# A change to a kernel

A Trainium2 kernel in raw Bass. Each change is traced through the code before it is run; then its result is given, and at the end why.

## The inputs

From the reference program:

~~~python
D_MODEL = 1024
BATCH = 1
SEQ = 512
DEPTH = 2
GRID_W = 64
CTX_LEN = 256
EPS = 1e-6
N_MOD = 6
F32 = jnp.float32
SSD_HEADS = 8
SSD_HEAD_DIM = 64
SSD_INNER = SSD_HEADS * SSD_HEAD_DIM
SSD_GROUPS = 2
SSD_STATE = 64
SSD_CONV_W = 3
SSD_CHUNK = 128
SSD_CONV_DIM = SSD_INNER + 2 * SSD_GROUPS * SSD_STATE
DIFF_HEADS = 4
DIFF_QK_DIM = 32
DIFF_V_DIM = 2 * DIFF_QK_DIM
DIFF_INNER = DIFF_HEADS * DIFF_V_DIM
MLA_HEADS = 4
MLA_Q_LORA = 192
MLA_KV_LORA = 128
MLA_NOPE = 64
MLA_ROPE = 32
MLA_V = 64
MLA_INNER = MLA_HEADS * MLA_V
MIX_WIDTH = SSD_INNER + DIFF_INNER + MLA_INNER
SSD_COLS = 2 * SSD_INNER + 2 * SSD_GROUPS * SSD_STATE + 2 * SSD_HEADS
DIFF_COLS = 3 * DIFF_HEADS * DIFF_V_DIM
MLA_COLS = MLA_Q_LORA + MLA_KV_LORA + MLA_ROPE
IN_COLS = SSD_COLS + DIFF_COLS + MLA_COLS
N_EXPERTS = 16
EC_CAPACITY = 2
EXPERT_FF = 1024
ROPE_BASE = 10000.0
Q_BLOCK = 128
kernel_name = 'hybrid_ssd_diffattn_mla_ecmoe_dit'
~~~

The reference program's inputs, by name, type and shape:

~~~text
x: float32 [1, 512, 1024]
c: float32 [1, 1024]
ctx: float32 [1, 256, 1024]
c_ctx: float32 [1024]
ada_w: float32 [2, 1024, 6144]
ada_b: float32 [2, 6144]
norm_mix_pre: float32 [2, 1024]
norm_mix_post: float32 [2, 1024]
norm_ffn_pre: float32 [2, 1024]
norm_ffn_post: float32 [2, 1024]
w_in: float32 [2, 1024, 2416]
ssd_conv_w: float32 [2, 3, 768]
ssd_conv_b: float32 [2, 768]
ssd_a_log: float32 [2, 2, 8]
ssd_dt_bias: float32 [2, 2, 8]
ssd_d: float32 [2, 8]
ssd_norm: float32 [2, 512]
diff_lam_q1: float32 [2, 32]
diff_lam_k1: float32 [2, 32]
diff_lam_q2: float32 [2, 32]
diff_lam_k2: float32 [2, 32]
diff_subln: float32 [2, 64]
mla_q_norm: float32 [2, 192]
mla_w_q_up: float32 [2, 192, 384]
mla_kv_norm: float32 [2, 128]
mla_w_kv_up: float32 [2, 128, 512]
w_out: float32 [2, 1024, 1024]
router_w: float32 [2, 1024, 16]
router_b: float32 [2, 16]
w_gate: float32 [2, 16, 1024, 1024]
w_up: float32 [2, 16, 1024, 1024]
w_down: float32 [2, 16, 1024, 1024]
~~~

## The kernel

This version passes the check below. Parts that the changes do not touch are left out, as marked.

~~~python
import itertools
import math
from contextlib import ExitStack
import numpy as np
import concourse.bass as bass
from concourse import mybir
ALU = mybir.AluOpType
ACT = mybir.ActivationFunctionType
F32 = mybir.dt.float32
U32 = mybir.dt.uint32
AX_X = mybir.AxisListType.X
AX_XY = mybir.AxisListType.XY
P = 128
D = 1024
KD = D // P
DEPTH = 2
CTX, SEQ, GRID_W = 256, 512, 64
# ... lines 18 to 21 left out
SH, SP, SG, SN = 8, 64, 2, 64
HPG = SH // SG
SI = SH * SP
CONV_T = (SI + 2 * SG * SN) // P
DH, DQ, DV = 4, 32, 64
MH, MQL, MKL, MN, MR, MV = 4, 192, 128, 64, 32, 64
MQK = MN + MR
# ... lines 29 to 34 left out
NE, FF = 16, 1024
CAP_L, CAP_C = 2 * SEQ // NE, 2 * CTX // NE
# ... lines 37 to 44 left out
SILU_AT = 6
K_ID, K_TRU, K_TRL, K_ROT, K_ONE = (i * P for i in range(5))
K_COS = 5 * P
K_SIN = K_COS + SEQ
K_EPS = K_SIN + SEQ
K_MAP = K_EPS + 1
K_TWO = K_MAP + 4
K_SEG = K_TWO + 8
K_GRP = K_SEG + 7
K_ROW = K_GRP + SG
K_SEL = K_ROW + 3
K_END = K_SEL + NE
R_ADAB, R_MPRE, R_FPRE, R_MPOST, R_FPOST = 0, 48, 56, 64, 72
R_CW, R_CB, R_QN, R_KVN, R_SN, R_SUB, R_C = 80, 98, 104, 106, 107, 111, 112
# ... lines 59 to 125 left out
    at, n = {}, 0
# ... lines 127 to 273 left out
    def filled(self, j, turn=0):
        return self.s_full[j % NSLOT], turn + (j // NSLOT + 1)
    def freed(self, j, turn=0):
        return self.s_free[j % NSLOT], turn + (j // NSLOT + 1)
    def empty(self, j, turn=0):
# ... lines 279 to 282 left out
    def next(self, sem, k=1):
        self.n[sem.name] = self.n.get(sem.name, 0) + k
        return sem, self.n[sem.name]
# ... lines 286 to 288 left out
def build(nc, T, out):
    JOB = JOBS
    with ExitStack() as ctx:
        def sb(name, cols, dt=F32):
            return ctx.enter_context(nc.sbuf_tensor(name, [P, cols], dt))
        def sem(name):
            return ctx.enter_context(nc.semaphore(name))
        ring = [sb(f"ring{i}", KD * BLK) for i in range(RING)]
        X = sb("resid", NT * D)
        K = sb("const", K_END)
# ... lines 299 to 311 left out
        small = sb("small", 488)
        dummy = sb("mark", 8)
        ssum, rstd = sb("ssum", 64), sb("rstd", 64)
# ... lines 315 to 318 left out
        A = sb("arena", arena_cols)
# ... lines 320 to 326 left out
        J = Slots(ps, [sem(f"ps_full{i}") for i in range(NSLOT)], [sem(f"ps_free{i}") for i in range(NSLOT)],
                  (s_load, 16 * N_FIRST))
        dve_step, act_step = sem("dve_step"), sem("act_step")
        dve_ph, act_ph, pool_ph = sem("dve_phase"), sem("act_phase"), sem("pool_phase")
        s_hsc, s_no = sem("context_rows_stored"), sem("row_numbers_loaded")
        S = {n: sem(n) for n in [
# ... lines 333 to 337 left out
            "cb_full", "cb_out", "seg_full_f", "seg_full_b", "seg_out_f", "seg_out_b", "z_full", "z_out", "z_ready",
            "y_full", "y_out", "rec_full", "rec_out", "gated", "dt_floor", "dt_log", "log_ready", "cb_dots", "x_ready", "coef_ready", "x_rstd", "ac_ready",
# ... lines 340 to 346 stand in the diff
        s_fzero, s_hst = sem("sum_rows_zeroed"), sem("rows_stored")
        got_lat, got_ctx = ([sem(f"got_{n}{i}") for i in range(2)] for n in ("lat", "ctx"))
        put_lat, put_ctx = sem("put_lat"), sem("put_ctx")
        def kc(c, n=P):
            return K[:, c:c + n]
        ident, ones, eps = kc(K_ID), kc(K_ONE), K[:, K_EPS:K_EPS + 1]
        def Xt(t):
            return X[:, t * D:(t + 1) * D]
        def ar(at, n):
            assert at + n <= arena_cols, (at, n)
            return A[:, at:at + n]
# ... lines 358 to 375 left out
        KH = [ar(a2 + (6 + h) * TOK, TOK) for h in range(DH)]
        QH = [X[:, h * TOK:(h + 1) * TOK] for h in range(DH)]
# ... lines 378 to 393 left out
        XB = view(xr(0, CONV_T * TOK), m=CONV_T)
# ... lines 395 to 416 left out
        rn, rn2 = ar(a1 + 10 * D, D), ar(a1 + 11 * D, D)
        htok = view(ar(0, NT * D), t=NT)
# ... lines 419 to 424 stand in the diff
        aT = [ar(b1 + i * 256, 256) for i in range(2)]
        aT_c = [ar(16704, 256), ar(15584, 256)]
        ex, idu, gv = ar(15360, 6 * NE), ar(15456, CAP_L), ar(15520, CAP_L)
        slotr = ar(15584, 6 * P)
        slots, rows, nearer_ = ar(16352, 6 * 48), ar(16640, 3 * NE), ar(16688, NE)
# ... lines 430 to 438 left out
        mod3 = mod[:, :].rearrange("p (m s) -> p m s", s=2)
        cA, cF, cGm, cGf = (coef[:, 16 * i:16 * i + 16].rearrange("p (k s) -> p k s", s=2) for i in range(4))
# ... lines 441 to 443 left out
        rows_hbm = nc.dram_tensor("normed_rows", (TOK, D), F32).ap()
# ... lines 445 to 448 left out
        y_l, got_l, xl, hT_l = ([ar(m0 + 1024 * n + i * 512, 512) for i in range(2)] for n in range(4))
        hid_l = ar(m0 + 4608, 512)
# ... lines 451 to 454 left out
        def sum_piece(px, n):
            i, p = divmod(n, 2 * (NT - CT))
            t, hf = divmod(p, 2)
            return (px[1][:, 0:512], px[2][:, 0:512], px[3][:, 512:1024])[n % 3], i, t, hf
        def expert_banks(l):
            return [J.tile(JOB[l, "lg"] + i) for i in range(NSLOT)]
# ... lines 461 to 467 stand in the diff
                      "a": ((0, 4, ar(0, 4096)),),
# ... lines 469 to 475 stand in the diff
        TURNS = [[len(earlier_blocks(l, n)) + 1 for n in range(6 * NE)] for l in range(DEPTH)]
        def expert_block(l, n):
            b, turn = HOMES[l][n], TURNS[l][n]
# ... lines 479 to 488 left out
        def small_loads(load, l, pack_to=None, rows_to=None, ups_to=None):
            pk = pack[:, l * P:(l + 1) * P]
            def rows(at, src, n):
# ... lines 492 to 530 left out
        def _(sp):
# ... lines 532 to 630 left out
            for t in range(CT, NT):
                sp.wait_ge(S["out_ready"], t - CT + 1)
                sp.dma_start(out[0, (t - CT) * P:(t - CT + 1) * P, :], Xt(t)).then_inc(s_out, 16)
            sp.wait_ge(s_out, 16 * (NT - CT))
        @block.gpsimd
        def _(pool):
# ... lines 637 to 639 left out
            pool.memset(small[:, :], 0.0).then_inc(s_zero, 1)
# ... lines 641 to 644 left out
                    pool.wait_ge(*g.next(s))
            halves_in, quarters_in = (rows_hbm.rearrange("t (a n) -> (t a) n", a=a) for a in (2, 4))
# ... lines 647 to 652 stand in the diff
                pool.indirect_dma_start(got_c[e % 2], None, quarters_in[0:4 * CTX, :], at_rows(e, NE)).then_inc(got_ctx[e % 2], 16)
            def add_context_rows(l, e):
# ... lines 655 to 669 left out
            for l in range(DEPTH):
# ... lines 671 to 720 left out
                for i, t in enumerate(q):
# ... lines 722 to 726 left out
                    if l == DEPTH - 1:
                        pool.wait_ge(S["x_ready"], 2 * (stored(l) - nq) + i + 1)
                        pool.dma_start(x_hbm[t * P:(t + 1) * P, :], Xt(t)).then_inc(s_xst, 16)
                    pool.wait_ge(S["xn_ready"], (l + 1) * NT + stored(l) - nq + i + 1)
                    pool.dma_start(rows_hbm[t * P:(t + 1) * P, :], htok[:, t - q[0], :])\
# ... lines 732 to 743 stand in the diff
                    if e >= 4 and l < DEPTH - 1:
                        add_context_rows(l, e - 4)
# ... lines 746 to 750 left out
                if l < DEPTH - 1:
                    pool.wait_ge(S["gu_lat"], NE * (l + 1))
# ... lines 753 to 767 left out
        def _(act):
# ... lines 769 to 798 left out
            def rows_out(l, part):
                j, dst = rows_job(l, part, 0), mrow[(3 * l + part) % 2][:, :]
                if j is None:
                    act.wait_ge(half_used, rows_signalled(l, part, 3))
                    act.activation(dst, J.tile(ada_job(l, part, 0))[:, 0:BLK], ACT.Copy).then_inc(S["mod_rows"], 1)
                else:
                    act.wait_ge(*J.filled(j))
                    act.activation(dst, J.tile(j)[:, 0:BLK], ACT.Copy).then_inc(*J.free(j))
            def columns_out(l, part):
                j = ada_job(l, part, 3)
                act.wait_ge(*J.filled(j))
                act.activation(mraw[:, 32 * part:32 * part + 32].rearrange("p (b c s) -> p b c s", b=4, s=2),
                               J.tile(j)[:, BLK:BLK + 32].rearrange("p (c b s) -> p b c s", c=4, s=2), ACT.Copy)\
                    .then_inc(*J.free(j))
            def residual_rstd(t0, t1):
                r = slice(56 + t0, 56 + t1)
                act.activation(rstd[:, r], ssum[:, r], ACT.Ln, bias=eps, scale=1.0 / D).then_inc(act_step, 1)
# ... lines 816 to 823 stand in the diff
                for b in range(2):
                    for c in (0, 64):
                        ins = act.activation(dsts[2 * m + b][c:c + 64, 0:CTX], src[64 * b:64 * b + 64, :], ACT.Copy, scale=scale)
                return ins
            def context_latents_out(l):
# ... lines 829 to 832 left out
                act.activation(MT[0][:, :, lc:MLA_COLS], two[:, :, lc:MLA_COLS], ACT.Copy).then_inc(*J.free(j))
# ... lines 834 to 856 left out
            for l in range(DEPTH):
# ... lines 858 to 868 left out
                for m in range(4):
                    j, scale = jb("qk") + m, DQ ** -0.5 if m < 2 else 1.0
# ... lines 871 to 913 left out
                    copy_out(PT_d[u % 2][:, 0:nk], J.tile(unit("turn", u))[:, 0:nk], unit("turn", u))
# ... lines 915 to 922 left out
                def turned_latents(i):
# ... lines 924 to 926 left out
                    for s, (dst, r0, r1, col) in enumerate(((cq0, 0, P, R_QN), (cq1, 0, MQL - P, R_QN + 1),
# ... lines 928 to 930 left out
                        ins = act.activation(dst[r0:r1, i * 256:i * 256 + 256].rearrange("p (b n) -> p b n", b=2),
                                             v4[r0:r1, :, s, :], ACT.Copy,
                                             scale=1.0 if col is None else pc[r0:r1, col:col + 1])
# ... lines 934 to 966 left out
                    copy_out(PT_m[u % 4][:, 0:nk], J.tile(pair("turn", u))[:, 0:nk], pair("turn", u))
# ... lines 968 to 992 left out
                for m in range(CONV_T):
# ... lines 994 to 996 left out
                    act.activation(XB[:, m, on], J.tile(j)[:, on], ACT.Identity, bias=pc[:, R_CB + m:R_CB + m + 1],
                                   scale=pc[:, R_CW + CONV_T + m:R_CW + CONV_T + m + 1]).then_inc(S["conv_mid"], 1)
# ... lines 999 to 1011 left out
                act.activation(CR, J.tile(jb("acT"))[:, 0:TOK], ACT.Identity, bias=K[:, K_SEG + 4:K_SEG + 5],
                               scale=K[:, K_SEG + 5:K_SEG + 6]).then_inc(*J.free(jb("acT")))
                act.wait_ge(*J.filled(jb("acT") + 1))
                act.activation(CL, J.tile(jb("acT") + 1)[:, 0:TOK], ACT.Identity, bias=K[:, K_SEG + 5:K_SEG + 6],
                               scale=K[:, K_SEG + 6:K_SEG + 7]).then_inc(*J.free(jb("acT") + 1))
# ... lines 1017 to 1024 left out
                def gate_squares(c):
# ... lines 1026 to 1031 left out
                    if completed(c, q):
                        at, n, each = norm_columns(completed(c, q))
# ... lines 1034 to 1081 left out
                act.activation(rbias[0:NE, :], J.tile(jb("rb"))[0:NE, 0:2], ACT.Copy).then_inc(*J.free(jb("rb")))
                act.wait_ge(*J.freed(jb("rb")))
                for s in range(2):
                    ins = act.activation(rdiag[0:NE, s * NE:(s + 1) * NE], K[0:NE, K_ID:K_ID + NE], ACT.Copy,
                                         scale=rbias[0:NE, s:s + 1])
                ins.then_inc(S["bias_spread"], 1)
                def tail(kind, i):
                    return tail_job(jb("tail"), nq, kind, i)
                def normed(i):
# ... lines 1091 to 1097 stand in the diff
                        .then_inc(*J.free(tail("turn", i)))
                copy_out(rrow, J.tile(jb("rb") + 1)[:, 0:2 * NE], jb("rb") + 1)
# ... lines 1100 to 1125 left out
                n0, px = l * NE, expert_banks(l)
                def hidden(e):
                    if ctx_on:
# ... lines 1129 to 1137 stand in the diff
                    act.wait_ge(S["down_lat"], n0 + e + 1)
                    if not ctx_on:
                        if e // 2 == LAST_PAIRS[1]:
                            act.wait_ge(S["lat_turned"], n0 + NE)
                        else:
                            act.wait_ge(S["sums_full"], 2 * (NT - CT) * (e // 2))
                        to = slice(CAP_L * (e % 2), CAP_L * (e % 2 + 1))
                        for hf in range(2):
                            r = slice(hf * CAP_L, (hf + 1) * CAP_L)
                            ins = act.activation(pair_rows[e // 2][to, hf * 512:(hf + 1) * 512], px[1][r, 512:1024], ACT.Copy,
                                                 scale=row_gate[r, e:e + 1])
                        ins.then_inc(S["y_lat"], 1)
                        return
                    if e >= 2:
                        act.wait_ge(put_lat, 16 * (n0 + e - 1))
                    act.activation(y_l[e % 2], px[1][:, 512:1024], ACT.Copy, scale=row_gate[:, e:e + 1]).then_inc(S["y_lat"], 1)
                for e in range(NE):
                    if not ctx_on and e == NE - 1:
                        weighted(e - 1)
                    hidden(e)
                    if e == NE - 1:
# ... lines 1159 to 1166 stand in the diff
                        ins = act.activation(GBf[l][0][:, hf * 512:(hf + 1) * 512], px[1 + hf][:, 0:512], ACT.Copy)
                    ins.then_inc(*J.free(jb("gf")))
# ... lines 1169 to 1222 left out
        def _(dve):
# ... lines 1224 to 1240 left out
            def rows_added(l, part, b):
                j, dst = ada_job(l, part, b), mrow[(3 * l + part) % 2][:, :]
# ... lines 1243 to 1266 left out
            for l in range(DEPTH):
# ... lines 1268 to 1589 left out
                def gate(c):
# ... lines 1591 to 1620 left out
                def tail(kind, i):
                    return tail_job(jb("tail"), nq, kind, i)
# ... lines 1623 to 1632 left out
                    dve.tensor_copy(fT[i % 2], J.tile(tail("turn", i))[:, :]).then_inc(S["ft_ready"], 1)
                def mixed_out(i):
                    j = tail("mix", i)
                    dve.wait_ge(*J.filled(j))
                    if i >= 2:
                        dve.wait_ge(*J.filled(tail("out", i - 2)))
                    TT(mixT[i % 2][:, 0:6, :], view(J.tile(j)[:, 0:6 * P], k=6),
                       fac[:, 0:6].unsqueeze(2).to_broadcast([P, 6, P]), ALU.mult).then_inc(*J.free(j))
                n0, px = l * NE, expert_banks(l)
                def modulated_rows(x, dst, src, n, parts, s, turned, done):
                    dve.wait_ge(S[turned], n0 + x + 1)
                    x4 = dst.rearrange("p (c h n) -> p c h n", h=parts, n=n)
                    TT(x4, src.rearrange("p (c h n) -> p c h n", h=parts, n=n),
                       cF[:, :, s].rearrange("p (h c) -> p c h", h=parts).unsqueeze(3)
                       .to_broadcast([P, KD // parts, parts, n]), ALU.mult).then_inc(dve_step, 1)
# ... lines 1648 to 1657 stand in the diff
                    dve.wait_ge(S["xn_ready"], (l + 1) * NT + stored(l) - nq + i + 1)
                    return dve.scalar_tensor_tensor(ex[:, c:c + NE], o[:, p:p + NE], rstd[:, 56 + t:57 + t],
                                                    rrow[:, s:s + NE], ALU.mult, ALU.add)
                def affinities(g, n, done):
# ... lines 1662 to 1665 left out
                    TT(e4, e4, top.unsqueeze(3).to_broadcast([P, 2, n, NE]), ALU.subtract).then_inc(S["shifted"], 1)
                    dve.wait_ge(*v.next(S["router_exp"]))
                    dve.tensor_reduce(tot, e4, AX_X, ALU.add).then_inc(dve_step, 1)
# ... lines 1669 to 1732 left out
                lg = J.tile(jb("lg"))
# ... lines 1734 to 1757 left out
                ins.then_inc(*J.free(jb("lg")))
                dve.wait_ge(*J.freed(jb("lg")))
                two = rows[:, 0:2 * NE].rearrange("p (a n) -> p a n", n=NE)
                dve.scalar_tensor_tensor(two, slots[:, 0:128].rearrange("p (a n) -> p a n", n=64)[:, :, 0:NE], 2.0,
                                         K[:, K_ROW:K_ROW + 2].unsqueeze(2).to_broadcast([P, 2, NE]), ALU.mult, ALU.add)
                early, late = slots[:, 144:144 + NE], slots[:, 208:208 + NE]
# ... lines 1764 to 1776 stand in the diff
                    if e >= 2:
                        dve.wait_ge(put_ctx, 16 * (n0 + e - 1))
                    dve.tensor_scalar(y_c[e % 2], px[2][:, 0:256], row_gate[:, NE + e:NE + e + 1], None,
# ... lines 1780 to 1789 stand in the diff
                        dve.wait_ge(S["sums_full"], 2 * (NT - CT) * (e - 1))
                    for i, dst in enumerate(spot_tiles[e % 2]):
                        ins = dve.tensor_scalar(dst, last_no[:, i * P:(i + 1) * P], last_rows[:, e:e + 1], None, ALU.is_equal)
                    ins.then_inc(S["spots_ready"], 1)
                def sums_added(e, p0, p1):
                    for n in range(2 * (NT - CT) * e + p0, 2 * (NT - CT) * e + p1):
                        src, _, t, hf = sum_piece(px, n)
                        dst = Fa[:, CT + t, hf * 512:(hf + 1) * 512]
                        dve.wait_ge(S["sums_full"], n + 1)
                        if e:
                            dve.wait_ge(S["sums_out"], n + 1 - 2 * (NT - CT))
                            TT(dst, dst, src, ALU.add).then_inc(S["sums_out"], 1)
# ... lines 1802 to 1814 left out
                for e in range(NE):
                    if ctx_on and e == NE - 1:
                        for s in (1, 0):
                            TT(diagf[s], ident.unsqueeze(1).to_broadcast([P, KD, P]),
                               cGf[:, :, s].unsqueeze(2).to_broadcast([P, KD, P]), ALU.mult).then_inc(S["diag_ready"], 1)
                    if ctx_on and e:
                        hidden_ctx(e)
                    if not ctx_on and e == NE - 1:
                        dve.wait_ge(S["down_lat"], n0 + NE - 1)
                        TT(last_diag, ident.unsqueeze(1).to_broadcast([P, KD, P]),
                           cGf[:, :, 0].unsqueeze(2).to_broadcast([P, KD, P]), ALU.mult).then_inc(S["diag_ready"], 1)
                    sums = not ctx_on and 3 <= e < NE - 1 and e % 2
                    if sums:
                        sums_added(e // 2 - 1, 0, 3)
# ... lines 1829 to 1837 stand in the diff
                    if e + 2 < NE:
                        modulated_lat(e + 2)
# ... lines 1840 to 1846 stand in the diff
                phase()
                def normed(t):
                    dve.wait_ge(*v.next(S["x_rstd"]))
                    dve.tensor_scalar(Fa[:, t, :], Xt(t), rstd[:, 56 + t:57 + t], None, ALU.mult).then_inc(S["xn_ready"], 1)
# ... lines 1851 to 1904 left out
        def _(pe):
# ... lines 1906 to 1938 left out
            def block_rows(l, part, b, first=None):
# ... lines 1940 to 1945 left out
                at = SILU_AT - 2 * b
# ... lines 1947 to 1955 left out
            def early_rows(l):
                for i, b in enumerate(EARLY):
                    pe.wait_ge(ring_full[i], 16 * (PRE_BLOCKS // RING + 1))
                    at = SILU_AT - 2 * b
# ... lines 1960 to 2001 left out
                pe.wait_ge(S["xn_ready"], NT + len(query_tiles(0)) + t + 1)
# ... lines 2003 to 2040 left out
            for l in range(DEPTH):
# ... lines 2042 to 2126 left out
                    turn_tile(unit("turn", u), lambda k: PD[u % 2][0][:, k * P:(k + 1) * P], n_keys(q[u % nq]) // P)
# ... lines 2128 to 2236 left out
                    turn_tile(pair("turn", u), lambda k: PM[u % 3][:, k * P:(k + 1) * P], n_keys(q[u // 2 % nq]) // P)
# ... lines 2238 to 2406 left out
                def tail(kind, i):
                    return tail_job(jb("tail"), nq, kind, i)
# ... lines 2409 to 2411 left out
                def turned(i):
                    pe.wait_ge(S["x_ready"], 2 * (stored(l) - nq) + i + 1)
                    turn_tile(tail("turn", i), lambda k: Xt(q[i])[:, k * P:(k + 1) * P])
# ... lines 2415 to 2421 left out
                        ins = mm(J.tile(tail("turn", i))[r:r + 32, 0:P], wrs[s][:, k * 32:(k + 1) * 32],
                                 fT[i % 2][:, k * P:(k + 1) * P], start=k < 4, stop=k >= 4)
# ... lines 2424 to 2476 left out
                n0, px = l * NE, expert_banks(l)
# ... lines 2478 to 2482 left out
                lg = J.tile(j)
# ... lines 2484 to 2497 left out
                def slots_turned():
                    pe.wait_ge(*w_.next(S["topk_ready"]))
                    pe.wait_ge(*w_.next(S["gates_spread"]))
                    for c in (0, 1, 3, 4):
                        ins = pe.transpose(lg[:, 640 + c * 48:640 + c * 48 + 2 * NE], slotr[0:2 * NE, c * P:(c + 1) * P],
                                           K[0:2 * NE, K_ID:K_ID + 2 * NE])
                    ins.then_inc(S["choice_turned"], 1)
                def block(n):
                    pieces, full, value = expert_block(l, n)
# ... lines 2507 to 2548 stand in the diff
                    return ins
                def sums_up(e, p0, p1):
# ... lines 2551 to 2553 left out
                    for n in range(2 * (NT - CT) * e + p0, 2 * (NT - CT) * e + p1):
                        o, i, t, hf = sum_piece(px, n)
# ... lines 2556 to 2559 left out
                def gate_up(e, n):
                    pe.wait_ge(S["lat_mod"], n0 + e + 1)
                    if e:
                        pe.wait_ge(S["silu_lat"], n0 + e)
                        pe.wait_ge(S["hid_lat"], n0 + e)
                        if ctx_on:
# ... lines 2566 to 2571 stand in the diff
                                ins = mm(px[0][hf * 64:hf * 64 + 64, col:col + 512], xl[e % 2][:, at:at + CAP_L],
                                         w[c][:, hf * 512:hf * 512 + 512], start=b + c == 0, stop=b * c == 3)
                        return ins
                    gate, up = block(n), block(n + 1)
                    ins = lat(0, gate, 0)
# ... lines 2577 to 2583 stand in the diff
                        ins = context_gate_up(e, 0, gate, up)
                    ins.then_inc(S["blocks_used"], 1)
                    if not ctx_on and 3 <= e < NE - 1 and e % 2:
                        sums_up(e // 2 - 1, 0, 3)
                    gate, up = block(n + 2), block(n + 3)
                    if both:
                        context_gate_up(e, 1, gate, up).then_inc(S["gu_ctx"], 1)
                    ins = lat(1, gate, 0)
# ... lines 2592 to 2607 stand in the diff
                    return ins
                def latent_down_ready(e):
                    pe.wait_ge(S["hidT_lat"], n0 + e + 1)
                    if e:
                        pe.wait_ge(S["y_lat"], n0 + e)
                def context_down_ready(e):
                    pe.wait_ge(S["hidT_ctx"], n0 + e + 1)
                    if e:
                        pe.wait_ge(S["y_ctx"], n0 + e)
                def down(e, n):
# ... lines 2618 to 2627 left out
                    ins.then_inc(S["blocks_used"], 1)
# ... lines 2629 to 2631 left out
                    if ctx_on and e:
                        context_down(e, 1, w).then_inc(S["down_ctx"], 1)
# ... lines 2634 to 2640 stand in the diff
                    context_down(NE - 2, 1, w[1]).then_inc(S["down_ctx"], 1)
                    latent_down_ready(NE - 2)
                    latent_down(0, w[0]).then_inc(S["blocks_used"], 1)
                    context_down_ready(NE - 1)
                    x = [block(n + 2), block(n + 3)]
# ... lines 2646 to 2659 stand in the diff
                    pe.wait_ge(S["rows_mod"], n0 + 1)
                    gate, up = block(0), block(1)
                    context_gate_up(0, 0, gate, up)
                    gate, up = block(2), block(3)
                    context_gate_up(0, 1, gate, up, range(3))
# ... lines 2665 to 2684 stand in the diff
                    for hf in range(2):
                        ins = mm(px[1 + hf][:, 0:512], ones, last_diag[:, 4 * hf:4 * hf + 4, :].rearrange("p k n -> p (k n)"),
# ... lines 2687 to 2695 left out
                for e in range(NE):
# ... lines 2697 to 2699 left out
                    if ctx_on and e == 0:
                        pe.wait_ge(S["rows_mod"], n0 + 2)
                        pe.wait_ge(S["hid_ctx"], n0 + 1)
                        n = BLOCKS[l].index((0, 1, 0))
                        context_gate_up(1, 0, block(n), block(n + 1))
                    if ctx_on and e == NE - 1:
                        last_downs()
# ... lines 2707 to 2717 stand in the diff
                        block_rows(l + 1, 0, b)
                    phase(1)
# ... lines 2720 to 2726 left out
                else:
                    down(NE - 1, BLOCKS[l].index((2, NE - 1, 0)))
                    pe.wait_ge(S["hid_lat"], n0 + NE)
                    pe.wait_ge(S["lat_mod"], n0 + NE)
# ... lines 2731 to 2753 left out
~~~

## The check

Each version is built for the chip and then run in the instruction-level simulator with its race detector on. The run must end, and the outputs must be finite and agree with the reference within bounds. A version can fail by a data race, a semaphore race, a deadlock, NaN or inf, wrong values, a read of memory that it has not written, or a refusal by the build. The simulator fills memory that was never written with NaN and refuses most reads of bytes that still belong to an earlier tile. The race detector takes semaphore waits and drains, with what follows from them, as order. Queue order serves between TensorE's matmuls and transposes, except in the row-tile case below; on another engine it does not order a compute instruction's write after an earlier compute instruction's read, whatever the distance. It also counts as data races, when nothing orders them, two engines on one PSUM bank and 32-partition quadrant, reads included; two matmuls from different row tiles of one tiling mode into one bank and quadrant; and two Pool instructions in which different Q7 cores both read or both write the same 16 partitions, the cores being counted from each operand's start partition. A wait on an engine's compute instruction covers its earlier compute instructions. Most reads of SBUF or PSUM bytes last written under another tensor's name are refused, padding included.

## Change 1, to the kernel above

~~~diff
--- before.py
+++ after.py
@@ -340,7 +340,7 @@
             "dec_exp", "w_ready", "mask_ready", "xw_ready", "g_rstd", "diag_ready", "m_rstd",
             "router_exp", "aff_ready", "bias_spread", "shifted", "logits_up", "topk_ready", "ft_ready", "routed", "wr_scaled", "top_found", "gates_spread", "spots_ready", "sums_out", "early_rows",
             "out_ready",
-            "gu_ctx", "gu_lat", "hid_turned", "hid_ctx_turned", "rows_turned", "lat_turned", "down_lat", "down_ctx", "blocks_used",
+            "gu_ctx", "gu_lat", "hid_turned", "rows_final", "rows_spread", "rows_turned", "lat_turned", "down_lat", "down_ctx", "blocks_used",
             "silu_ctx", "silu_lat", "hid_ctx", "hid_lat", "hidT_lat", "hidT_ctx", "rows_mod", "lat_mod", "y_lat", "y_ctx"]}
         extra_full = [sem(f"extra_full{i}") for i in range(EXTRA)]
         last_full = {n: sem(f"last_full_{n}") for n in LAST_HOMES if n not in range(RING)}
@@ -419,6 +419,11 @@
         Fa = view(ar(NT * D, NT * D), t=NT)
         b0 = 2 * NT * D
         b1 = b0 + NE * 96
+        def by_quarters(ap):
+            return ap.rearrange("p (k a r) -> p k a r", k=KD, r=32)
+        def token_row(l, i):
+            row = htok[:, i, :]
+            return row.rearrange("p (a k r) -> p k a r", k=KD, r=32) if l < DEPTH - 1 else row
         fT = [ar(13312 + i * D, D) for i in range(2)]
         lgT, wrs, rbias = ar(21504, TOK), [ar(22272 + i * KD * 32, KD * 32) for i in range(2)], ar(22784, 2)
         rdiag, rrow = ar(22786, 2 * NE), ar(22818, 2 * NE)
@@ -461,7 +466,7 @@
         extra_homes = [((0, 4, extra[i]),) for i in range(EXTRA)]
         m1 = m0 + 5120
         got_c, xc, hT_c, y_c = ([ar(m1 + 512 * n + i * 256, 256) for i in range(2)] for n in (0, 1, 4, 5))
-        sg_c, hid_c = (ar(m1 + 1024 + i * 512, 512) for i in range(2))
+        sg_c, hid_c = (ar(m1 + 1024 + i * 512, 256) for i in range(2))
         last_homes = {"dead": ((0, 1, wqu[:, 0:1024]), (1, 2, wkv[:, 0:1024]), (2, 3, kc(K_COS, 1024)), (3, 4, mrows[:, :])),
                       "wide": ((0, 2, X[:, 0:2048]), (2, 4, ar(4096, 2048))),
                       "x": ((0, 4, X[:, CT * D:NT * D]),),
@@ -469,7 +474,13 @@
                       "b": ((0, 2, ar(6144, 2048)), (2, 4, ar(m1, 2048))),
                       "d": ((0, 3, ar(m1 + 2048, 3072)), (3, 4, ar(m0 + 3584, 1024)))}
         zero = A[:, arena_cols - 256:arena_cols]
-        row_no, row_gate = small[:, 0:32].bitcast(U32), small[:, 32:64]
+        row_no, row_gate, row_quarter = small[:, 0:32].bitcast(U32), small[:, 32:64], small[:, 64:96].bitcast(U32)
+        def in_chunks(ap, n):
+            return ap.rearrange("p (k n) -> p k n", n=n)
+        def turned_blocks(ap, n):
+            return ap.rearrange("p (k h t) -> p h k t", h=n, t=32)
+        def block_rows_of(ap, n):
+            return ap.rearrange("p (h k r) -> p h k r", h=n, r=32)
         BLOCKS = [expert_blocks(l)[0] for l in range(DEPTH)]
         LET_GO = [expert_blocks(l)[1] for l in range(DEPTH)]
         HOMES = [block_homes(l) for l in range(DEPTH)]
@@ -647,6 +658,10 @@
             halves_sum, quarters_sum = ([s.rearrange("t (a n) -> (t a) n", a=a) for s in sum_hbm] for a in (2, 4))
             def at_rows(e, c):
                 return bass.IndirectOffsetOnAxis(ap=row_no[:, c + e:c + e + 1], axis=0)
+            def gather_quarters(e):
+                for h in range(2):
+                    at = bass.IndirectOffsetOnAxis(ap=row_quarter[:, h * NE + e:h * NE + e + 1], axis=0)
+                    pool.indirect_dma_start(got_l[e % 2][:, h * 256:(h + 1) * 256], None, quarters_in, at).then_inc(got_lat[e % 2], 16)
             def gather_lat(e):
                 pool.indirect_dma_start(got_l[e % 2], None, halves_in, at_rows(e, 0)).then_inc(got_lat[e % 2], 16)
             def gather_ctx(e):
@@ -732,12 +747,13 @@
                         .then_inc(s_hst if t >= CT else s_hsc, 16)
                 phase()
                 pool.wait_ge(s_hst, 16 * (NT - CT) * (l + 1))
-                gather_lat(0)
-                gather_lat(1)
+                gather = gather_quarters if l < DEPTH - 1 else gather_lat
+                gather(0)
+                gather(1)
                 for e in range(2, NE + 3):
                     if e < NE:
                         pool.wait_ge(S["lat_turned"], l * NE + e - 1)
-                        gather_lat(e)
+                        gather(e)
                         if l < DEPTH - 1:
                             pool.wait_ge(S["rows_turned"], l * NE + e - 1)
                             gather_ctx(e)
@@ -816,8 +832,8 @@
                 act.wait_ge(*a.next(act_step))
                 act.activation(rstd[:, r], rstd[:, r], ACT.Exp, scale=-0.5).then_inc(act_step, 1)
                 act.wait_ge(*a.next(act_step))
-            def norm_tile(dst, t):
-                act.activation(dst, Xt(t), ACT.Copy, scale=rstd[:, 56 + t:57 + t]).then_inc(S["xn_ready"], 1)
+            def norm_tile(dst, t, src=None):
+                act.activation(dst, Xt(t) if src is None else src, ACT.Copy, scale=rstd[:, 56 + t:57 + t]).then_inc(S["xn_ready"], 1)
             def modulate(dst, src, k, s):
                 return act.activation(dst, src, ACT.Identity, bias=mod3[:, k, s:s + 1], scale=cA[:, k, s:s + 1])
             def context_heads_out(dsts, m, src, scale):
@@ -1091,7 +1107,10 @@
                     act.wait_ge(*a.next(S["x_ready"]))
                     square(q[i], rn)
                     residual_rstd(q[i], q[i] + 1)
-                    norm_tile(htok[:, i, :], q[i])
+                    if ctx_on:
+                        norm_tile(token_row(l, i), q[i], by_quarters(Xt(q[i])))
+                    else:
+                        norm_tile(token_row(l, i), q[i])
                 def logits_out(i):
                     act.wait_ge(S["routed"], stored(l) - nq + i + 1)
                     act.activation(lgT[:, q[i] * P:(q[i] + 1) * P], J.tile(tail("turn", i))[:, 0:P], ACT.Copy)\
@@ -1129,9 +1148,11 @@
                         act.wait_ge(S["gu_ctx"], n0 + e + 1)
                         if e:
                             act.wait_ge(S["hid_ctx"], n0 + e)
-                        act.activation(sg_c[64:P, :], px[1][0:64, 0:512], ACT.Silu).then_inc(S["silu_ctx"], 1)
+                        act.activation(sg_c, px[1][:, 0:256], ACT.Silu).then_inc(S["silu_ctx"], 1)
                     act.wait_ge(S["gu_lat"], n0 + e + 1)
-                    if e:
+                    if e and ctx_on:
+                        act.wait_ge(S["hidT_lat"], n0 + e)
+                    elif e:
                         act.wait_ge(S["hid_lat"], n0 + e)
                     act.activation(hid_l, px[0][:, 0:512], ACT.Silu).then_inc(S["silu_lat"], 1)
                 def weighted(e):
@@ -1159,8 +1180,9 @@
                         log_exp_table()
                     if e and (ctx_on or e < NE - 1):
                         weighted(e - 1)
-                    act.wait_ge(S["hid_turned"], n0 + e + 1)
-                    act.activation(hT_l[0], px[2][:, 512:1024], ACT.Copy).then_inc(S["hidT_lat"], 1)
+                    if not ctx_on:
+                        act.wait_ge(S["hid_turned"], e + 1)
+                        act.activation(hT_l[0], px[2][:, 512:1024], ACT.Copy).then_inc(S["hidT_lat"], 1)
                 if not ctx_on:
                     act.wait_ge(*J.filled(jb("gf")))
                     for hf in range(2):
@@ -1648,10 +1670,22 @@
                     dve.wait_ge(*v.next(dve_step))
                     TT(x4, x4, mod3[:, 24:32, s].rearrange("p (h c) -> p c h", h=parts).unsqueeze(3)
                        .to_broadcast([P, KD // parts, parts, n]), ALU.add).then_inc(S[done], 1)
+                def turned_rows(dst, src, h, s, turned, done):
+                    dve.transpose(turned_blocks(dst, h), block_rows_of(src, h)).then_inc(S[turned], 1)
+                    x3, n = in_chunks(dst, 32 * h), 32 * h
+                    dve.wait_ge(*v.next(S[turned]))
+                    TT(x3, x3, cF[:, :, s].unsqueeze(2).to_broadcast([P, KD, n]), ALU.mult).then_inc(dve_step, 1)
+                    dve.wait_ge(*v.next(dve_step))
+                    TT(x3, x3, mod3[:, 24:32, s].unsqueeze(2).to_broadcast([P, KD, n]), ALU.add).then_inc(S[done], 1)
                 def modulated_lat(x):
-                    modulated_rows(x, xl[x % 2], px[3][:, 0:512], CAP_L, 2, 0, "lat_turned", "lat_mod")
+                    if not ctx_on:
+                        modulated_rows(x, xl[x % 2], px[3][:, 0:512], CAP_L, 2, 0, "lat_turned", "lat_mod")
+                        return
+                    dve.wait_ge(got_lat[x % 2], 32 * (x // 2 + 1))
+                    turned_rows(xl[x % 2], got_l[x % 2], 2, 0, "lat_turned", "lat_mod")
                 def modulated_ctx(x):
-                    modulated_rows(x, xc[x % 2], px[3][:, 512:768], CAP_C, 4, 1, "rows_turned", "rows_mod")
+                    dve.wait_ge(got_ctx[x % 2], 16 * (x // 2 + 1))
+                    turned_rows(xc[x % 2], got_c[x % 2], 1, 1, "rows_turned", "rows_mod")
                 idi = idu.bitcast(U32)
                 def scaled_logits(i, o, p):
                     t, c, s = q[i], expert_column(q[i]), NE if q[i] < CT else 0
@@ -1764,13 +1798,21 @@
                 TT(row_gate[:, 0:NE], early, late, ALU.max)
                 TT(nearer_, early, late, ALU.is_ge).then_inc(dve_step, 1)
                 dve.wait_ge(*v.next(dve_step))
-                dve.copy_predicated(rows[:, NE:2 * NE], nearer_.bitcast(U32), rows[:, 0:NE]).then_inc(dve_step, 1)
-                dve.wait_ge(*v.next(dve_step))
-                if not ctx_on:
+                dve.copy_predicated(rows[:, NE:2 * NE], nearer_.bitcast(U32), rows[:, 0:NE]).then_inc(S["rows_final"], 1)
+                dve.wait_ge(S["rows_final"], l + 1)
+                if ctx_on:
+                    dve.tensor_copy(row_no[:, 0:NE], rows[:, NE:2 * NE])
+                    dve.wait_ge(S["rows_spread"], 1)
+                    dve.scalar_tensor_tensor(slots[:, 240:272], lg[:, 0:2 * NE], 2.0,
+                                             K[:, K_ROW + 2:K_ROW + 3].to_broadcast([P, 2 * NE]), ALU.mult, ALU.add)\
+                        .then_inc(dve_step, 1)
+                    dve.wait_ge(*v.next(dve_step))
+                    dve.tensor_copy(row_quarter, slots[:, 240:272])
+                else:
                     for i in range(2):
                         r = slice(i * CAP_L, (i + 1) * CAP_L)
                         dve.tensor_copy(last_rows[r, :], rows[r, NE:2 * NE].rearrange("p (a b) -> p a b", b=2)[:, :, i])
-                dve.tensor_copy(row_no[:, 0:NE], rows[:, NE:2 * NE])
+                    dve.tensor_copy(row_no[:, 0:NE], rows[:, NE:2 * NE])
                 phase()
                 def weighted(e):
                     dve.wait_ge(S["down_ctx"], n0 + e + 1)
@@ -1780,10 +1822,19 @@
                                       ALU.mult).then_inc(S["y_ctx"], 1)
                 def hidden_ctx(e):
                     dve.wait_ge(S["silu_ctx"], n0 + e + 1)
-                    TT(hid_c[64:P, :], sg_c[64:P, :], px[1][64:P, 0:512], ALU.mult).then_inc(S["hid_ctx"], 1)
+                    if e:
+                        dve.wait_ge(S["hidT_ctx"], n0 + e)
+                    TT(hid_c, sg_c, px[1][:, 256:512], ALU.mult).then_inc(S["hid_ctx"], 1)
                 def hidden_ctx_out(e):
-                    dve.wait_ge(S["hid_ctx_turned"], n0 + e + 1)
-                    dve.tensor_copy(hT_c[e % 2], px[3][:, 768:1024]).then_inc(S["hidT_ctx"], 1)
+                    dve.wait_ge(S["hid_ctx"], n0 + e + 1)
+                    if e >= 2:
+                        dve.wait_ge(S["down_ctx"], n0 + e - 1)
+                    dve.transpose(in_chunks(hT_c[e % 2], 32), in_chunks(hid_c, 32)).then_inc(S["hidT_ctx"], 1)
+                def hidden_lat_out(e):
+                    dve.wait_ge(S["hid_lat"], n0 + e + 1)
+                    if e:
+                        dve.wait_ge(S["down_lat"], n0 + e)
+                    dve.transpose(turned_blocks(hT_l[0], 2), block_rows_of(hid_l, 2)).then_inc(S["hidT_lat"], 1)
                 def spots(e):
                     dve.wait_ge(s_no, 16)
                     if e >= 2:
@@ -1829,9 +1880,11 @@
                     dve.wait_ge(S["silu_lat"], n0 + e + 1)
                     TT(hid_l, hid_l, px[0][:, 512:1024], ALU.mult).then_inc(S["hid_lat"], 1)
                     if ctx_on and e:
-                        if 2 <= e < NE - 1:
+                        hidden_ctx_out(e)
+                        if e >= 2:
                             weighted(e - 1)
-                        hidden_ctx_out(e)
+                    if ctx_on:
+                        hidden_lat_out(e)
                     if sums:
                         sums_added(e // 2 - 1, 3, 8)
                         spots(e // 2 + 1)
@@ -1840,7 +1893,6 @@
                         if ctx_on:
                             modulated_ctx(e + 2)
                 if ctx_on:
-                    weighted(NE - 2)
                     weighted(NE - 1)
                     dve.wait_ge(s_late, 16 * N_LATE)
                     parameters(l + 1)
@@ -2507,42 +2559,23 @@
                     pe.wait_ge(full, value)
                     return [buf[:, k * D:(k + 1) * D] for k0, k1, buf in pieces for k in range(k1 - k0)]
                 def latent_rows_turned(x):
-                    pe.wait_ge(got_lat[x % 2], 16 * ((n0 + x) // 2 + 1))
+                    pe.wait_ge(got_lat[x % 2], 16 * (n0 + x // 2 + 1))
                     if x:
                         pe.wait_ge(S["lat_mod"], n0 + x)
                     for c in range(4):
                         ins = pe.transpose(px[3][:, c * P:(c + 1) * P], got_l[x % 2][:, c * P:(c + 1) * P], ident)
                     ins.then_inc(S["lat_turned"], 1)
-                def context_rows_turned(x):
-                    pe.wait_ge(got_ctx[x % 2], 16 * ((n0 + x) // 2 + 1))
-                    if x:
-                        pe.wait_ge(S["rows_mod"], n0 + x)
-                        pe.wait_ge(S["hidT_ctx"], n0 + max(x - 1, 1))
-                    for c in range(2):
-                        ins = pe.transpose(px[3][:, 512 + c * P:512 + (c + 1) * P], got_c[x % 2][:, c * P:(c + 1) * P],
-                                           ident)
-                    ins.then_inc(S["rows_turned"], 1)
-                def rows_turned(x):
-                    latent_rows_turned(x)
-                    if ctx_on:
-                        context_rows_turned(x)
                 def context_gate_up(e, b, gate, up, cs=range(4)):
                     for c in cs:
-                        at = (c % 2) * P + (2 * b + c // 2) * CAP_C
-                        for i, (w, hf) in enumerate(((gate, 0), (gate, 1), (up, 0), (up, 1))):
-                            ins = mm(px[1][32 * i:32 * i + 32, 0:512], xc[e % 2][:, at:at + CAP_C],
-                                     w[c][:, hf * 512:hf * 512 + 512], start=b + c == 0, stop=b * c == 3)
+                        at = (4 * b + c) * CAP_C
+                        for w, col in ((gate, 0), (up, 256)):
+                            for a in range(4):
+                                ins = mm(px[1][32 * a:32 * a + 32, col:col + 256], xc[e % 2][:, at:at + CAP_C],
+                                         by_quarters(w[c])[:, :, a, :], start=b + c + col == 0, stop=b * c == 3 and col > 0)
                     return ins
-                def context_hidden_turned(e):
-                    pe.wait_ge(S["hid_ctx"], n0 + e + 1)
-                    pe.wait_ge(S["rows_mod"], n0 + (min(e + 2, NE) if e else 1))
-                    for c in range(4):
-                        ins = pe.transpose(px[3][:, 768 + c * 64:832 + c * 64], hid_c[64:P, c * P:(c + 1) * P],
-                                           K[64:P, K_ID + 64:K_ID + P])
-                    ins.then_inc(S["hid_ctx_turned"], 1)
                 def context_down(e, b, w):
                     for c in range(4):
-                        at = c * 64 + b * CAP_C
+                        at = (4 * b + c) * CAP_C
                         for i in range(4):
                             ins = mm(px[2][32 * i:32 * i + 32, 0:256], hT_c[e % 2][:, at:at + CAP_C],
                                      w[c][:, i * 256:(i + 1) * 256], start=b + c == 0, stop=b * c == 3)
@@ -2566,6 +2599,14 @@
                             pe.wait_ge(S["hid_ctx"], n0 + e)
                     both = ctx_on and e > 0
                     def lat(b, w, col):
+                        if ctx_on:
+                            for c in range(4):
+                                at = (4 * b + c) * CAP_L
+                                for h, a in itertools.product(range(2), range(4)):
+                                    ins = mm(px[0][32 * a:32 * a + 32, col + 256 * h:col + 256 * h + 256],
+                                             xl[e % 2][:, at + 32 * h:at + 32 * h + 32], by_quarters(w[c])[:, :, a, :],
+                                             start=b + c + h == 0, stop=b * c * h == 3)
+                            return ins
                         for c in range(4):
                             at = c * P + b * CAP_L
                             for hf in range(2):
@@ -2577,7 +2618,7 @@
                     if e == 0:
                         ins.then_inc(S["gate_used"], 1)
                     ins = lat(0, up, 512)
-                    if e == 0:
+                    if e == 0 and not ctx_on:
                         latent_rows_turned(1)
                     if both and e > 1:
                         pe.wait_ge(S["rows_mod"], n0 + e + 1)
@@ -2592,16 +2633,14 @@
                     if e == 0 and gates_alone(l) > 1:
                         ins.then_inc(S["gate_used"], 1)
                     lat(1, up, 512).then_inc(S["gu_lat"], 1)
-                def hidden_turned(e, with_context=True):
-                    if ctx_on and e and with_context:
-                        context_hidden_turned(e)
+                def hidden_turned(e):
                     pe.wait_ge(S["hid_lat"], n0 + e + 1)
                     for c in range(4):
                         ins = pe.transpose(px[2][:, 512 + c * P:512 + (c + 1) * P], hid_l[:, c * P:(c + 1) * P], ident)
                     ins.then_inc(S["hid_turned"], 1)
                 def latent_down(b, w):
                     for c in range(4):
-                        at = c * P + b * CAP_L
+                        at = (4 * b + c) * CAP_L if ctx_on else c * P + b * CAP_L
                         for hf in range(2):
                             ins = mm(px[1][hf * 64:hf * 64 + 64, 512:1024], hT_l[0][:, at:at + CAP_L],
                                      w[c][:, hf * 512:hf * 512 + 512], start=b + c == 0, stop=b * c == 3)
@@ -2634,7 +2673,6 @@
                     latent_down(1, w).then_inc(S["down_lat"], 1)
                 def last_downs():
                     n = BLOCKS[l].index((2, NE - 2, 0))
-                    context_hidden_turned(NE - 1)
                     context_down_ready(NE - 2)
                     w = [block(n), block(n + 1)]
                     context_down(NE - 2, 0, w[0])
@@ -2646,14 +2684,11 @@
                     context_down(NE - 1, 0, x[0])
                     context_down(NE - 1, 1, x[1]).then_inc(S["down_ctx"], 1)
                     latent_down(1, w[1]).then_inc(S["down_lat"], 1)
-                    hidden_turned(NE - 1, with_context=False)
                     gate_rows(last_gate_job(l, 1), diagf[1])
                     parameters_turned(l + 1)
                     latent_down_ready(NE - 1)
                     latent_down(0, x[0]).then_inc(S["blocks_used"], 1)
                     latent_down(1, x[1]).then_inc(S["down_lat"], 1)
-                if ctx_on:
-                    context_rows_turned(0)
                 busy_meanwhile(2 if ctx_on else 4)
                 affinities_turned()
                 if ctx_on:
@@ -2665,20 +2700,23 @@
                     busy_meanwhile(6)
                     slots_turned()
                     context_gate_up(0, 1, gate, up, range(3, 4)).then_inc(S["gu_ctx"], 1)
+                    pe.wait_ge(S["rows_final"], l + 1)
+                    for h, a in itertools.product(range(2), range(4)):
+                        ins = mm(lg[32 * a:32 * a + 32, h * NE:(h + 1) * NE], K[:, K_ID + 32 * h:K_ID + 32 * h + 32],
+                                 rows[:, NE:2 * NE], start=True, stop=True)
+                    ins.then_inc(S["rows_spread"], 1)
                 else:
                     busy_meanwhile(23)
                     slots_turned()
                 phase(1)
                 busy_meanwhile(6 if ctx_on else 16)
                 if ctx_on:
-                    context_hidden_turned(0)
                     pe.wait_ge(S["hidT_ctx"], n0 + 1)
-                    pe.wait_ge(*J.freed(tail("turn", nq - 2)))
-                    context_rows_turned(1)
                     for b in range(2):
                         ins = context_down(0, b, block(4 + b))
                     ins.then_inc(S["down_ctx"], 1)
-                latent_rows_turned(0)
+                if not ctx_on:
+                    latent_rows_turned(0)
                 def last_gate_rows():
                     pe.wait_ge(*w_.next(S["diag_ready"]))
                     pe.wait_ge(S["sums_out"], 2 * (NT - CT) * LAST_PAIRS[0])
@@ -2707,11 +2745,12 @@
                         continue
                     if e and not (ctx_on and e == 1) and (ctx_on or e < NE - 1):
                         down(e - 1, BLOCKS[l].index((2, e - 1, 0)))
-                    hidden_turned(e)
+                    if not ctx_on:
+                        hidden_turned(e)
                     if e == (0 if ctx_on else NE - 2):
                         down(e, BLOCKS[l].index((2, e, 0)))
-                    if e + 2 < NE:
-                        rows_turned(e + 2)
+                    if not ctx_on and e + 2 < NE:
+                        latent_rows_turned(e + 2)
                 if ctx_on:
                     pe.wait_ge(S["y_ctx"], n0 + NE)
                     for b in range(EARLY[0]):
~~~

### Trace

1. Hunks in order.
 - Semaphores: `hid_ctx_turned` goes, `rows_final` and `rows_spread` come.
 - `by_quarters`, `token_row` permute the stored rows in layer 0.
 - `sg_c`, `hid_c` shrink to 256 columns. `row_quarter` takes `small[:, 64:96]`, and three view helpers appear.
 - Pool: `gather_quarters` makes two gathers per expert.
 - ACT: `norm_tile` takes a source; Silu of `px[1][:, 0:256]`; a `hidT_lat` wait; the `hT_l` copy only in layer 1.
 - DVE: `turned_rows`, the quarter-number build, `hidden_lat_out`, moved `weighted`.
 - PE: transposes through `px[3]` and context `hid` dropped in layer 0, quartered gate/up, `rows_spread` matmuls.

2. Row layout. `token_row` sends source column k\*128+32a+r to a\*256+k\*32+r, so quarter a of an HBM row holds (k, r). Partition 32a+t of `got_l`, column 256h+32k+r, is then feature 128k+32a+r of token 32h+t. `dve.transpose(turned_blocks(dst, h), block_rows_of(src, h))` flips each 32×32 block in place, giving `xl[32a+r, 64k+32h+t]`. Partition equals the feature within chunk k, which is what `cF[:, :, s]` needs. For context h=1 gives `xc[p, 32k+t]`. The layout holds; both operands have the same shape.

3. Gather indices. Is `row_quarter` right? The matmul with `K[:, K_ID + 32*h : +32]` gives `lg[32a+m, 16h+e]` = `rows[32h+m, 16+e]`, partitions 0–63, so half 0 of each row number: 2·token. Doubled plus column `K_ROW + 2` gives 4·token plus that column. The column's contents are left out; only this third column would suit quarters of context rows, which `quarters_in[0:4 * CTX, :]` places from row 0. `rows` is written on all 128 partitions, so zero weights meet finite numbers. `slots[:, 240:272]` fits 288 columns and misses `late` at 208:224.

4. PSUM around `lg`. PE waits `rows_final` ≥ 1, which follows DVE's `J.free(jb("lg"))`; DVE waits `rows_spread` ≥ 1 before its read. The next visible writer of `px[0]` is `gate_up(0)`, behind `lat_mod`, which DVE raises later in its own queue. The dummy work of `busy_meanwhile` is left out. Only one PSUM input feeds the `scalar_tensor_tensor`. The two `start=True` groups of a quadrant each finish in one matmul, and the Trainium skill says the flag clears bits, not data.

5. Counts. `dve_step` loses one increment and one `v.next`, then gains one of each in layer 0. `got_lat[i]` receives 8·32=256 in layer 0; layer 1 waits 16\*(16 + x//2 + 1), beginning at 272. `32 * (x // 2 + 1)` requires both gathers complete, and the next pair waits for `lat_turned` of the previous. `v.next(S[turned])` runs 1..16, matching DVE's own increments. `hid_turned` now counts only in layer 1, hence `e + 1`; `hidT_lat` is 16 after layer 0 whichever engine adds later.

6. Accumulation flags. In `lat`, bank `col//512`, quadrant a: the first matmul is b=c=h=0 with start; h=1 then finds clear bits and overwrites, later chunks add. In `context_gate_up` the gate at column 0 starts, the up at 256 does not. K is 128 rows throughout, so no two row tiles meet. Free size is 256. The moving operand `by_quarters(w[c])[:, :, a, :]` is [128, 8, 32] against an output [32, 256]; the counts agree, and a check of dimensions by the builder is not visible.

7. Hidden chain. Output columns of quadrant a are (k, r), so transposed `hid_l` gives `hT_l[32a+r, 64k+32h+t]`; `at = (4 * b + c) * CAP_L` selects chunk 4b+c. The context form uses `CAP_C` on `hT_c`. Both match the down weights' row chunks.

8. Buffer reuse. `hid_l`: ACT waits `hidT_lat` ≥ e before overwriting. `hT_l[0]`: DVE waits `down_lat` ≥ e. `hid_c`: waits `hidT_ctx` ≥ e. `hT_c[e % 2]`: waits `down_ctx` ≥ e−1. `xl[e % 2]` for e+2 is written after `silu_lat` e+1, which follows `gu_lat`. `xc` for e+2 follows `hidden_ctx(e)`, hence `gu_ctx`; for e=0 that call is left out, but PE's `context_down(0)` before the loop needs it earlier.

9. Deadlock, trip 1: DVE needs `down_lat` 1, issued by PE in trip 0 after `hidT_lat` 1, which needs no down. Trip 7: `weighted(6)` waits `down_ctx` 7; PE's `down(6)` follows `gate_up(7)` and needs `hidT_ctx` 7, `y_ctx` 6, `hidT_lat` 7, all from trip 6. `hidden_lat_out(7)` then needs `down_lat` 7 from the same down.
 Trip 15: PE raises `down_ctx` 15, then waits `hidT_ctx` 16 and `y_ctx` 15. DVE supplies them by `hidden_ctx_out(15)` and `weighted(14)`, both ahead of `hidden_lat_out(15)`, which waits `down_lat` 15. The cycle does not form, because `weighted(14)` moved into the loop; 1..14 there and 15 after it, once each.

10. Removed `J.freed(tail("turn", nq - 2))` wait: does `context_down(0)` now write `px[2]` while ACT still reads that tile? `logits_out` signals only by that free while writing `lgT`; the routing needs every tile's logits, and PE has already waited `topk_ready` and `rows_final`. The order survives transitively, given that routing reads all of `lgT`; those lines are left out.

11. Removed `hidden_turned(NE - 1)` before `gate_rows`: it carried `hid_lat` 16, protecting `px[0]`. PE's `hidT_ctx` 16 wait covers DVE's earlier multiply, which itself waited on `silu_lat`. The bank is free. `px[3]` has no visible layer 0 expert reader left.

12. Operands. The transposes are SBUF to SBUF in multiples of 32. `norm_tile` uses partition plus three dims on both sides. `small[:, 64:96]` may have another user in lines left out; no printed line uses it.

13. Weighing: no printed line shows a fault. The riskiest new access is the single `hid_l`/`hT_l[0]` pair turned on DVE, closed by `act.wait_ge(S["hidT_lat"], n0 + e)` and `dve.wait_ge(S["down_lat"], n0 + e)`. Residual doubt lies in the unseen use of `small` and the builder's operand checks. The forecast is that the version passes.

Verdict before the run: it passes the check (chance of passing: 77 in 100).

### Result

The version passed the check. It also gave the right result on a Trainium2 chip.

## Why change 1 passed

A near version failed with a data race:

~~~text
RaceCondition: Single-core race (core 0)
WRITE(arena) without proper synchronization with prior op READ(arena) which is DVE instruction #577, but this WRITE is only synchronized with DVE instructions through #575.
Prior Instruction I-4350 : DVE StreamTranspose wait:S[down_lat]>=1 out=[dt.float32@arena_set+15360:[[22912, 128], [32, 2], [64, 8], [1, 32]]] in=[dt.float32@arena_set+16896:[[22912, 128], [1, 512]]]  update:S[hidT_lat]++1
Current Instruction I-2077 : ACT Activation wait:S[hid_lat]>=2 out=[dt.float32@arena_set+16896:[[22912, 128], [1, 512]]] in=[dt.float32@ps3_set:[[1024, 128], [1, 512]], 0, 1, 0] func=ActivationFunctionType.Silu  update:S[silu_lat]++1
~~~

From that version to this one:

~~~diff
--- before.py
+++ after.py
@@ -1151,5 +1151,7 @@
                         act.activation(sg_c, px[1][:, 0:256], ACT.Silu).then_inc(S["silu_ctx"], 1)
                     act.wait_ge(S["gu_lat"], n0 + e + 1)
-                    if e:
+                    if e and ctx_on:
+                        act.wait_ge(S["hidT_lat"], n0 + e)
+                    elif e:
                         act.wait_ge(S["hid_lat"], n0 + e)
                     act.activation(hid_l, px[0][:, 0:512], ACT.Silu).then_inc(S["silu_lat"], 1)
@@ -1821,4 +1823,6 @@
                 def hidden_ctx(e):
                     dve.wait_ge(S["silu_ctx"], n0 + e + 1)
+                    if e:
+                        dve.wait_ge(S["hidT_ctx"], n0 + e)
                     TT(hid_c, sg_c, px[1][:, 256:512], ALU.mult).then_inc(S["hid_ctx"], 1)
                 def hidden_ctx_out(e):
~~~

The weakest place is the single buffer `hid_l`. In layer 0 its reader moves from PE to DVE: `dve.transpose(turned_blocks(hT_l[0], 2), block_rows_of(hid_l, 2))`. ACT overwrites it in the next trip.

In the kernel before the change, ACT waited on `hid_turned` every trip before copying `hT_l[0]`. PE's reads of `hid_l` were therefore over before the next Silu. The change drops that wait in layer 0.

`act.wait_ge(S["hidT_lat"], n0 + e)` replaces it: the transpose raises `hidT_lat` when it completes.

The near version kept `hid_lat` there. Its message pairs the transpose with `wait:S[down_lat]>=1` (trip 1, reading arena+16896) and the Silu with `wait:S[hid_lat]>=2` (trip 2, writing the same bytes). `hid_lat` is raised by the multiply, which comes before the transpose, so the Silu was ordered only through DVE #575, likely that multiply. The transpose is #577.

The rule comes from the message: a write must be ordered after the reader itself, not after an earlier instruction on the reader's engine. The Trainium skill says the engines run in parallel and synchronize only through semaphores. In the other direction, `dve.wait_ge(S["down_lat"], n0 + e)` protects `hT_l[0]`. The near version on a chip: not run.

The trace in hindsight. The forecast was right. Step 8 decided it: ACT "waits `hidT_lat` ≥ e before overwriting", and step 13 names that line with the `down_lat` wait as the riskiest point; the near version's message concerns the first of the two, on `hid_l`.

Step 12 is false where it says of `small[:, 64:96]` that "no printed line uses it": `pool.memset(small[:, :], 0.0)` is printed and writes those columns.

The recounts hold: 8·32=256, then 272; weighted 1..14 in the loop and 15 after it; slots 288 columns.

Steps 3, 4, 10, 11 and 12 rested partly on left-out lines: the constant column, the dummy work, the routing's reads, the bank of `gate_rows` and users of `small`. The pass settles those doubts for this check; the right result on the chip supports the values there.

To carry over. When the reader of a single buffer moves to another engine, find the semaphore which that read itself raises on completion, and check that the next writer waits on it or is otherwise ordered after that read's completion. A signal from an earlier instruction on the reader's engine does not cover the read.
